# A change to a kernel

A Trainium2 kernel in Tile for eight cores. Each change is traced through the code before it is run; then its result is given, and at the end why.

## The inputs

From the reference program:

~~~python
D_MODEL = 1024
BATCH = 1
SEQ = 2048
DEPTH = 1
PLE_DIM = 256
HG_HEADS = 8
HG_KEY = 128
HG_VAL = 128
HG_KWIDTH = HG_HEADS * HG_KEY
HG_WIDTH = HG_HEADS * HG_VAL
HG_CHUNK = 64
S5_GROUP = 16
S5_WIDTH = 512
S5_GROUPS = S5_WIDTH // S5_GROUP
S5_STATE = 64
DT_MIN = 0.001
DT_MAX = 0.1
NORM_EPS = 1e-6
IN_SIZES = (HG_KWIDTH, HG_KWIDTH, HG_WIDTH, HG_WIDTH, S5_WIDTH, S5_WIDTH, D_MODEL, D_MODEL)
IN_COLS = HG_KWIDTH * 2 + HG_WIDTH * 2 + S5_WIDTH * 2 + D_MODEL * 2
kernel_name = "hybrid_hgrn2_s5_gated_block"
_drawn_inputs = setup_float32
def setup_float32(seed: int = 0) -> dict:
    key = jax.random.key(0)
    ks = jax.random.split(key, 24)
    n = lambda k, shape, scale: jax.random.normal(k, shape, jnp.float32) * scale
    L, G, N, C = DEPTH, S5_GROUPS, S5_STATE, S5_GROUP
    a_im_base = jnp.pi * jnp.arange(N, dtype=jnp.float32)
    return {
        "x": n(ks[0], (BATCH, SEQ, D_MODEL), 1.0),
        "p": n(ks[1], (DEPTH, BATCH, SEQ, PLE_DIM), 1.0),
        "norm_g": 1.0 + n(ks[2], (L, D_MODEL), 0.02),
        "w_in": n(ks[3], (L, D_MODEL, IN_COLS), D_MODEL ** -0.5),
        "hg_lb": n(ks[4], (DEPTH + 1, HG_KWIDTH), 0.1),
        "hg_norm_g": 1.0 + n(ks[5], (L, HG_WIDTH), 0.02),
        "w_o_hg": n(ks[6], (L, HG_WIDTH, D_MODEL), HG_WIDTH ** -0.5),
        "s5_a_re": -0.5 + n(ks[7], (L, G, N), 0.01),
        "s5_a_im": a_im_base[None, None, :] + n(ks[8], (L, G, N), 0.01),
        "s5_log_dt": jax.random.uniform(ks[9], (L, G), jnp.float32, math.log(DT_MIN), math.log(DT_MAX)),
        "s5_b_re": n(ks[10], (L, G, N, C), (2.0 * C) ** -0.5),
        "s5_b_im": n(ks[11], (L, G, N, C), (2.0 * C) ** -0.5),
        "s5_c_re": n(ks[12], (L, G, C, N), N ** -0.5),
        "s5_c_im": n(ks[13], (L, G, C, N), N ** -0.5),
        "s5_d": n(ks[14], (L, G, C), 1.0),
        "w_glu": n(ks[15], (L, S5_WIDTH, 2 * S5_WIDTH), S5_WIDTH ** -0.5),
        "b_glu": n(ks[16], (L, 2 * S5_WIDTH), 0.01),
        "w_o_s5": n(ks[17], (L, S5_WIDTH, D_MODEL), S5_WIDTH ** -0.5),
        "w_out": n(ks[18], (L, D_MODEL, D_MODEL), D_MODEL ** -0.5),
        "ple_norm_g": 1.0 + n(ks[19], (L, D_MODEL), 0.02),
        "w_ple": n(ks[20], (L, PLE_DIM, D_MODEL), PLE_DIM ** -0.5),
        "w_ple_gate": n(ks[21], (L, D_MODEL, D_MODEL), D_MODEL ** -0.5),
        "final_norm_g": 1.0 + n(ks[22], (D_MODEL,), 0.02),
    }
def setup_float32(seed=0):
    import zlib
    import numpy as np
    out = dict(_drawn_inputs(seed))
    spreads = {}
    factors = {'norm_g': 4.389,
     'hg_norm_g': 60.724,
     's5_a_re': 64.0,
     's5_a_im': 52.616,
     's5_log_dt': 53.472,
     's5_b_re': 64.0,
     's5_b_im': 64.0,
     's5_c_re': 64.0,
     's5_c_im': 64.0,
     'b_glu': 168.24,
     'ple_norm_g': 200.0,
     'final_norm_g': 22.472,
     'p': 3.542,
     'w_ple': 3.544,
     'w_ple_gate': 5.042}
    for name, (base, spread) in spreads.items():
        noise = np.random.default_rng([zlib.crc32(name.encode()), seed]).standard_normal(out[name].shape)
        drawn = base * np.exp(spread * noise) if base else spread * noise
        out[name] = __import__('jax').numpy.asarray(drawn.astype(out[name].dtype))
    for name, factor in factors.items():
        out[name] = (out[name] * factor).astype(out[name].dtype)
    return out
def setup_inputs():
    return {k: jnp.asarray(v).astype(jnp.bfloat16) for k, v in setup_float32(0).items()}
~~~

## The kernel

This version passes the check below.

~~~python
import math
from contextlib import ExitStack
import ml_dtypes
import numpy as np
import concourse.bass as bass
from concourse import mybir
BF = mybir.dt.bfloat16
F32 = mybir.dt.float32
U8 = mybir.dt.uint8
ALU = mybir.AluOpType
ACT = mybir.ActivationFunctionType
ds = bass.ds
AXES = ("core_a", "core_b", "hbm")
EPS = 1e-6
TWO_PI = 2.0 * math.pi
MAGIC = 12582912.0
GELU_C = math.sqrt(2.0 / math.pi)
MULT, ADD, SUB, MAX, MIN = ALU.mult, ALU.add, ALU.subtract, ALU.max, ALU.min
LOGEXP = "natural_log_exp_and_others"
CLAMP = 43.0
def input_shard_spec():
    return {
        "hg_lb": (None, AXES),
        "hg_norm_g": (None, AXES),
        "s5_a_re": (None, AXES, None),
        "s5_a_im": (None, AXES, None),
        "s5_log_dt": (None, AXES),
        "s5_b_re": (None, AXES, None, None),
        "s5_b_im": (None, AXES, None, None),
        "s5_c_re": (None, AXES, None, None),
        "s5_c_im": (None, AXES, None, None),
        "s5_d": (None, AXES, None),
    }
CF_KEEP, CF_RMASK, CF_EXPO, CF_IOT, CF_SGN, CF_N = 0, 64, 576, 592, 657, 660
def _consts(nc):
    bf = ml_dtypes.bfloat16
    cb = np.zeros((128, 256), np.float32)
    cb[:, 0:128] = np.eye(128)
    cb[:, 128:256] = 1.0
    s = np.arange(128) % 64
    t = np.arange(64)
    cf = np.zeros((128, CF_N), np.float32)
    cf[:, CF_KEEP : CF_KEEP + 64] = t[None, :] >= s[:, None]
    cf[:, CF_RMASK : CF_RMASK + 512] = np.arange(512) % 64 != 0
    cf[:, CF_EXPO : CF_EXPO + 16] = np.array([7, 6, 5, 4, 3, 2, 1, 0, 1, 2, 3, 4, 5, 6, 7, 8], np.float32)
    cf[:, CF_IOT : CF_IOT + 65] = np.arange(65)
    sg = np.ones(128, np.float32)
    sg[64:] = -1.0
    cf[:, CF_SGN] = sg
    cf[:, CF_SGN + 1] = -sg
    return nc.inline_tensor(cb.astype(bf), name="cst_b"), nc.inline_tensor(cf, name="cst_f")
def kernel(tc, ins, outs):
    nc = tc.nc
    V, G, S, T, Q = nc.vector, nc.gpsimd, nc.scalar, nc.tensor, nc.sync
    cbd, cfd = _consts(nc)
    pid = nc.partition_id()
    GROUPS = [list(range(8))]
    x = ins["x"][0]
    w_in = ins["w_in"][0].rearrange("(k p) n -> p k n", p=128)
    out = outs[0][0]
    def tt(eng, o, a, b, op):
        eng.tensor_tensor(o, a, b, op)
    def sigm(dst, src, tmp, scale=-1.0):
        S.activation(tmp, src, ACT.Exp, scale=scale)
        S.activation(tmp, tmp, ACT.Ln, bias=1.0)
        S.activation(dst, tmp, ACT.Exp, scale=-1.0)
    with ExitStack() as es:
        cp = es.enter_context(tc.sbuf_pool(name="cp", bufs=1))
        ps = es.enter_context(tc.psum_pool(name="ps", bufs=2))
        def PS(tag, shape=(128, 512), dt=F32, name=None):
            return ps.tile(list(shape), dt, name=name or tag, tag=tag)
        S.preload_act_table_set(LOGEXP)
        cb = cp.tile([128, 256], BF, name="cb")
        cf = cp.tile([128, CF_N], F32, name="cf")
        ident = cb[:, 0:128]
        ones = cb[:, 128:256]
        keep = cf[:, CF_KEEP : CF_KEEP + 64]
        rmask = cf[:, CF_RMASK : CF_RMASK + 512]
        expo = cf[:, CF_EXPO : CF_EXPO + 16]
        iot = cf[:, CF_IOT : CF_IOT + 65]
        sgn = cf[:, CF_SGN : CF_SGN + 1]
        nsgn = cf[:, CF_SGN + 1 : CF_SGN + 2]
        wh = cp.tile([128, 8, 576], BF, name="wh")
        xT = [cp.tile([128, 8, 512], BF, name=f"xT{b}", tag=f"xT{b}") for b in range(4)]
        def load_wh(dst, src, n):
            Q.dma_start(wh[:, :, dst : dst + n], w_in[:, :, ds(pid * n + src, n)])
        def load_x(b):
            Q.dma_start_transpose(xT[b][:], x[512 * b : 512 * b + 512, :])
        vg_raw = cp.tile([8, 128], BF, name="vg_raw")
        vec_raw = cp.tile([48, 128], BF, name="vec_raw")
        G.memset(vec_raw[:], 0.0)
        G.dma_start(vg_raw[:, :], ins["norm_g"][0].rearrange("(k p) -> k p", p=128))
        G.dma_start(cb[:], cbd[:, :])
        G.dma_start(vec_raw[25:27, :], ins["hg_lb"][:, :])
        G.dma_start(vec_raw[32:36, 0:64], ins["s5_a_re"][0])
        G.dma_start(vec_raw[36:40, 0:64], ins["s5_a_im"][0])
        G.dma_start(vec_raw[24:25, :], ins["hg_norm_g"][:, :])
        G.dma_start(vec_raw[8:16, :], ins["ple_norm_g"][0].rearrange("(k p) -> k p", p=128))
        G.dma_start(vec_raw[16:24, :], ins["b_glu"][0].rearrange("(k p) -> k p", p=128))
        G.dma_start(vec_raw[40:48, :], ins["final_norm_g"][:].rearrange("(k p) -> k p", p=128))
        ldt_b = cp.tile([128, 4], BF, name="ldt_b")
        G.dma_start(ldt_b[:], ins["s5_log_dt"][0].partition_broadcast(128))
        B1b = cp.tile([128, 4, 16], BF, name="B1b")
        G.dma_start(B1b[0:64], ins["s5_b_re"][0].rearrange("g n c -> n g c"))
        G.dma_start(B1b[64:128], ins["s5_b_im"][0].rearrange("g n c -> n g c"))
        Cr = cp.tile([64, 2, 128], BF, name="Cr")
        G.dma_start(Cr[:, 0, 0:64], ins["s5_c_re"][0].rearrange("g c n -> (g c) n"))
        G.dma_start(Cr[:, 0, 64:128], ins["s5_c_im"][0].rearrange("g c n -> (g c) n"))
        Db = cp.tile([128, 1], BF, name="Db")
        G.dma_start(Db[0:64, :], ins["s5_d"][0].rearrange("g (c u) -> (g c) u", u=1))
        load_wh(0, 1024, 128)
        load_x(0)
        load_wh(128, 0, 128)
        load_wh(256, 2048, 128)
        Q.dma_start(cf[:], cfd[:, :])
        load_wh(512, 4096, 64)
        load_wh(384, 3072, 128)
        for b in range(1, 4):
            load_x(b)
        pn = cp.tile([64, 4, 256], BF, name="pn")
        Q.dma_start(pn[:], ins["p"][0, 0].rearrange("(b r) d -> r b d", b=4)[ds(pid * 64, 64)])
        vec = cp.tile([128, 8], F32, name="vec")
        pv = PS("ph", (128, 64), BF, name="pv")
        T.transpose(pv[:, 0:8], vg_raw[:, :], ident[0:8, 0:8])
        V.tensor_copy(vec[:], pv[:, 0:8])
        for lo, hi in ((0, 256), (256, 576)):
            for k in range(8):
                V.tensor_scalar(wh[:, k, lo:hi], wh[:, k, lo:hi], vec[:, k : k + 1], None, MULT)
        V.tensor_copy(vec_raw[32:40, 64:128], vec_raw[32:40, 0:64])
        pv2 = PS("ph", (128, 64), BF, name="pv2")
        T.transpose(pv2[:, 0:48], vec_raw[:, :], ident[0:48, 0:48])
        vec2 = cp.tile([128, 48], F32, name="vec2")
        V.tensor_copy(vec2[:], pv2[:, 0:48])
        plg = vec2[:, 8:16]
        bglu = vec2[:, 16:24]
        hgg = vec2[:, 24:25]
        are = vec2[:, 32:36]
        aim = vec2[:, 36:40]
        fgv = vec2[:, 40:48]
        lbt = cp.tile([128, 4], F32, name="lbt")
        V.tensor_tensor(lbt[:, 0:1], vec2[:, 25:26], vec2[:, 26:27], SUB)
        V.tensor_scalar(lbt[:, 0:1], lbt[:, 0:1], 40.0, -40.0, MIN, MAX)
        S.activation(lbt[:, 1:2], lbt[:, 0:1], ACT.Exp)
        S.activation(lbt[:, 2:3], lbt[:, 0:1], ACT.Exp, scale=-1.0)
        S.activation(lbt[:, 1:3], lbt[:, 1:3], ACT.Ln, bias=1.0)
        lb = cp.tile([128, 1], F32, name="lb")
        S.activation(lb[:], lbt[:, 2:3], ACT.Exp, scale=-1.0)
        ln1mlb = cp.tile([128, 1], F32, name="ln1mlb")
        V.tensor_scalar(ln1mlb[:], lbt[:, 1:2], -1.0, None, MULT)
        epsd = cp.tile([128, 1], F32, name="epsd")
        V.memset(epsd[:], EPS)
        oTs = [cp.tile([128, 8, 64], BF, name=f"oT{b}") for b in range(4)]
        yss = [cp.tile([128, 8, 32], BF, name=f"ysr{b}") for b in range(4)]
        keep8 = cp.tile([128, 4, 64], U8, name="keep8")
        V.tensor_copy(keep8[:], keep.unsqueeze(1).to_broadcast([128, 4, 64]))
        scTs = []
        for i in range(2):
            t = cp.tile([128, 4, 128], BF, name=f"scT{i}")
            G.memset(t[:], 0.0)
            scTs.append(t)
        st = cp.tile([128, 128], F32, name="st")
        G.memset(st[:], 0.0)
        gcar = cp.tile([128, 4], F32, name="gcar")
        G.memset(gcar[:], 0.0)
        wk = es.enter_context(tc.sbuf_pool(name="wk", bufs=1))
        cd = es.enter_context(tc.sbuf_pool(name="cd", bufs=2))
        BL = [dict() for _ in range(4)]
        def stage_a(b):
            d_ = BL[b]
            X = xT[b]
            hl = wk.tile([128, 512], F32, name="hl")
            rb = wk.tile([128, 512], F32, name="rb", bufs=2)
            prb = PS("pj", name="prb")
            for q in range(4):
                sqx = wk.tile([128, 2, 512], BF, name="sqx", bufs=2)
                Xq = X[:, 2 * q : 2 * q + 2, :]
                if q % 2 == 0:
                    S.activation(sqx[:], Xq, ACT.Square)
                else:
                    tt(V, sqx[:], Xq, Xq, MULT)
                for k in range(2):
                    T.matmul(prb[:], ones, sqx[:, k, :], start=(q == 0 and k == 0), stop=(q == 3 and k == 1))
            def proj(c0, n, name):
                p = PS("pj", (n, 512), name=name)
                for k in range(8):
                    T.matmul(p[:], wh[:, k, c0 : c0 + n], X[:, k, :], start=(k == 0), stop=(k == 7))
                return p
            S.activation(hl[:], prb[:], ACT.Ln, scale=1.0 / 1024, bias=epsd[:])
            S.activation(rb[:], hl[:], ACT.Exp, scale=-0.5)
            pf = proj(0, 128, "pf")
            fs = wk.tile([128, 512], F32, name="fs")
            tt(V, fs[:], pf[:], rb[:], MULT)
            V.tensor_scalar(fs[:], fs[:], -CLAMP, None, MAX)
            e = wk.tile([128, 512], F32, name="e")
            S.activation(e[:], fs[:], ACT.Exp, scale=-1.0)
            l1 = wk.tile([128, 512], F32, name="l1")
            S.activation(l1[:], e[:], ACT.Ln, scale=lb[:], bias=1.0)
            S.activation(e[:], e[:], ACT.Ln, bias=1.0)
            tt(V, l1[:], l1[:], e[:], SUB)
            V.scalar_tensor_tensor(fs[:], hl[:], 0.5, fs[:], MULT, ADD)
            tt(G, fs[:], fs[:], e[:], ADD)
            bb = wk.tile([128, 512], F32, name="bb")
            V.tensor_tensor_scan(bb[:], rmask, l1[:], 0.0, MULT, ADD)
            b3 = bb[:].rearrange("p (n t) -> p n t", t=64)
            sc9 = wk.tile([128, 9], F32, name="sc9", bufs=2)
            tt(V, sc9[:, 1:9], b3[:, :, 63], b3[:, :, 31], SUB)
            tt(V, sc9[:, 1:8], sc9[:, 1:8], b3[:, 1:8, 31], ADD)
            V.tensor_copy(sc9[:, 0:1], b3[:, 0:1, 31])
            S.activation(sc9[:], sc9[:], ACT.Exp)
            d = l1
            V.tensor_tensor(d[:].rearrange("p (n t) -> p n t", t=64), b3, b3[:, :, 31:32].to_broadcast([128, 8, 64]), SUB)
            e1 = wk.tile([128, 512], BF, name="e1")
            S.activation(e1[:], d[:], ACT.Exp)
            tt(G, fs[:], fs[:], d[:], ADD)
            km = wk.tile([128, 512], BF, name="km", bufs=2)
            S.activation(km[:], fs[:], ACT.Exp, scale=-1.0, bias=ln1mlb[:])
            pq = proj(128, 128, "pq")
            qm = wk.tile([128, 512], BF, name="qm", bufs=2)
            tt(V, qm[:], pq[:], rb[:], MULT)
            tt(V, qm[:], qm[:], e1[:], MULT)
            piv = PS("pj", (128, 4, 128), name="piv")
            for j in range(4):
                for k in range(8):
                    T.matmul(piv[:, j, :], X[:, k, 128 * j : 128 * j + 128], wh[:, k, 256:384], start=(k == 0), stop=(k == 7))
            iv = wk.tile([128, 4, 128], BF, name="iv", bufs=2)
            S.copy(iv[:], piv[:])
            pus = proj(512, 64, "pus")
            ud = wk.tile([128, 4, 64], BF, name="ud", bufs=2)
            pu4 = pus[:].rearrange("p (n j o) -> p o j n", j=4, o=2)
            rb4 = rb[:].rearrange("p (n j o) -> p o j n", j=4, o=2)
            for o in range(2):
                V.tensor_tensor(ud[64 * o : 64 * o + 64], pu4[:, o], rb4[64 * o : 64 * o + 64, o], MULT)
            pg = proj(384, 128, "pg")
            gv = wk.tile([128, 512], BF, name="gv")
            tt(V, gv[:], pg[:], rb[:], MULT)
            sg = wk.tile([128, 512], BF, name="sg", bufs=2)
            gx = wk.tile([128, 512], F32, name="gx")
            V.tensor_scalar(gx[:], gv[:], -CLAMP, None, MAX)
            sigm(sg[:], gx[:], gx[:])
            tt(G, sg[:], sg[:], gv[:], MULT)
            xo = cd.tile([128, 8, 64], BF, name="xo", bufs=4)
            G.tensor_copy(xo[:], X[:, :, ds(pid * 64, 64)])
            uo = cd.tile([128, 8, 64], BF, name="uo", bufs=4)
            tt(G, uo[:], xo[:], vec[:].unsqueeze(2).to_broadcast([128, 8, 64]), MULT)
            tt(G, uo[:], uo[:], rb[:, ds(pid * 64, 64)].unsqueeze(1).to_broadcast([128, 8, 64]), MULT)
            d_.update(km=km, qm=qm, iv=iv, sc9=sc9, sg=sg, ud=ud, xo=xo, uo=uo)
        def stage_h(b):
            d_ = BL[b]
            km, qm, iv, sc9, sg = (d_[n] for n in ("km", "qm", "iv", "sc9", "sg"))
            pk = PS("ph", (128, 4, 128), BF, name="pk")
            for p in range(4):
                T.transpose(pk[:, p, :], km[:, 128 * p : 128 * p + 128], ident)
            kT = wk.tile([128, 4, 128], BF, name="kT")
            S.copy(kT[:], pk[:])
            psc = PS("ph", (128, 4, 128), name="psc")
            for p in range(4):
                T.matmul(psc[:, p, :], km[:, 128 * p : 128 * p + 128], qm[:, 128 * p : 128 * p + 128], start=True, stop=True)
            scT = scTs[b % 2]
            for h in range(2):
                hp = slice(64 * h, 64 * h + 64)
                V.copy_predicated(scT[hp, :, hp], keep8[hp], psc[hp, :, hp])
            U = [PS("pu", (128, 4, 128), name="U") for _ in range(2)]
            for n in range(8):
                hp = slice(64 * (n % 2), 64 * (n % 2) + 64)
                T.matmul(U[n % 2][:, n // 2, :], kT[hp, n // 2, :], iv[hp, n // 2, :], start=True, stop=True)
            Z = wk.tile([128, 9, 128], F32, name="Z")
            Ab = wk.tile([128, 8, 128], BF, name="Ab")
            V.tensor_scalar(Z[:, 0, :], st[:], sc9[:, 0:1], None, MULT)
            G.tensor_copy(Ab[:, 0, :], Z[:, 0, :])
            tt(V, Z[:, 1, :], Z[:, 0, :], U[0][:, 0, :], ADD)
            for n in range(1, 8):
                V.scalar_tensor_tensor(Z[:, n + 1, :], Z[:, n, :], sc9[:, n : n + 1], U[n % 2][:, n // 2, :], MULT, ADD)
            for lo, hi in ((1, 4), (4, 8)):
                tt(G, Ab[:, lo:hi, :], Z[:, lo:hi, :], sc9[:, lo:hi].unsqueeze(2).to_broadcast([128, hi - lo, 128]), MULT)
            V.tensor_scalar(st[:], Z[:, 8, :], sc9[:, 8:9], None, MULT)
            po = PS("ph", (128, 512), name="po")
            for p in range(4):
                c0 = 128 * p
                T.matmul(po[:, c0 : c0 + 128], iv[:, p, :], scT[:, p, :], start=True, stop=False, skip_group_check=True)
                for h in range(2):
                    n = 2 * p + h
                    T.matmul(po[:, c0 + 64 * h : c0 + 64 * h + 64], Ab[:, n, :], qm[:, 64 * n : 64 * n + 64], start=False, stop=(h == 1), skip_group_check=True)
            sq = wk.tile([128, 512], BF, name="sq")
            S.activation(sq[:], po[:], ACT.Square)
            og = wk.tile([128, 512], BF, name="og", bufs=2)
            pss = PS("pu", name="pss")
            T.matmul(pss[:], ones, sq[:], start=True, stop=True)
            rr = wk.tile([128, 512], BF, name="rr")
            lr_ = wk.tile([128, 512], F32, name="lr_", tag="gx")
            S.activation(lr_[:], pss[:], ACT.Ln, scale=1.0 / 128, bias=epsd[:])
            S.activation(rr[:], lr_[:], ACT.Exp, scale=-0.5)
            V.scalar_tensor_tensor(og[:], po[:], hgg, rr[:], MULT, MULT)
            tt(V, og[:], og[:], sg[:], MULT)
            inc = cc.remote_dma_broadcast_einops(
                oTs[b][:],
                og[:].rearrange("p (s i) -> p s i", s=8),
                remote_sem=cc.sems[3 * b],
                rearrange="R p S f -> S p R f",
            )
            cc.wait_inc(cc.sems[3 * b], inc, acquire=[oTs[b][:]])
        def stage_s(b):
            d_ = BL[b]
            ud = d_["ud"]
            pxx = PS("ph", (128, 4, 64), name="pxx")
            for g in range(4):
                for j in range(4):
                    T.matmul(pxx[:, g, :], P1[:, g, j, :], ud[:, j, :], start=(j == 0), stop=(j == 3))
            m1 = wk.tile([128, 4, 65], F32, name="m1")
            m2 = wk.tile([128, 4, 64], F32, name="m2")
            i1 = slice(1, 65)
            i0 = slice(0, 64)
            tt(V, m1[:, :, 1:65], pxx[:], CS[:, 0, :, i1], MULT)
            tt(V, m2[0:64], pxx[64:128], CS[0:64, 1, :, i1], MULT)
            tt(V, m2[64:128], pxx[0:64], CS[64:128, 1, :, i1], MULT)
            tt(G, m1[:, :, 1:65], m1[:, :, 1:65], m2[:], ADD)
            V.tensor_copy(m1[:, :, 0], gcar[:])
            gg = wk.tile([128, 4, 65], F32, name="gg")
            V.tensor_tensor_scan(gg[:].rearrange("p g m -> p (g m)"), rho[:].rearrange("p g m -> p (g m)"), m1[:].rearrange("p g m -> p (g m)"), 0.0, MULT, ADD)
            gt = wk.tile([128, 4], F32, name="gt")
            tt(V, gcar[:], gg[:, :, 64], CS[:, 0, :, 64], MULT)
            tt(V, gt[0:64], gg[64:128, :, 64], CS[64:128, 1, :, 64], MULT)
            tt(V, gt[64:128], gg[0:64, :, 64], CS[0:64, 1, :, 64], MULT)
            tt(V, gcar[:], gcar[:], gt[:], ADD)
            gc_ = wk.tile([128, 4, 64], BF, name="gc_")
            gs_ = wk.tile([128, 4, 64], BF, name="gs_")
            tt(G, gc_[:], gg[:, :, 0:64], CS[:, 0, :, i0], MULT)
            tt(G, gs_[:], gg[:, :, 0:64], CS[:, 1, :, i0], MULT)
            py = PS("ph", (128, 4, 64), name="py")
            for j in range(4):
                for jj in range(j + 1):
                    T.matmul(py[:, j, :], Tm[:, j - jj, :], ud[:, jj, :], start=(jj == 0), stop=False)
                for g in range(4):
                    T.matmul(py[:, j, :], Oz[:, g, j].rearrange(fz), gc_[:, g, :], start=False, stop=False)
                    T.matmul(py[:, j, :], Opz[:, g, j].rearrange(fz), gs_[:, g, :], start=False, stop=(g == 3))
            y = wk.tile([128, 256], F32, name="y")
            pyf = py[:].rearrange("p j m -> p (j m)")
            S.copy(y[:], pyf)
            y2 = wk.tile([128, 256], F32, name="y2")
            S.activation(y2[:], pyf, ACT.Square)
            V.tensor_scalar(y2[:], y2[:], 0.044715, 1.0, MULT, ADD)
            tt(V, y2[:], y2[:], y[:], MULT)
            V.tensor_scalar(y2[:], y2[:], 40.0, -20.0, MIN, MAX)
            sigm(y2[:], y2[:], y2[:], scale=-2.0 * GELU_C)
            yg = wk.tile([128, 8, 4, 8], BF, name="yg", bufs=2)
            V.tensor_tensor(
                yg[:].rearrange("p r j n -> p j r n"),
                y[:].rearrange("p (j r n) -> p j r n", j=4, r=8),
                y2[:].rearrange("p (j r n) -> p j r n", j=4, r=8),
                MULT,
            )
            inc = cc.remote_dma_broadcast_einops(
                yss[b][:],
                yg[:].rearrange("p r j n -> p r (j n)"),
                remote_sem=cc.sems[3 * b + 1],
                rearrange="R p S f -> S p R f",
            )
            cc.wait_inc(cc.sems[3 * b + 1], inc, acquire=[yss[b][:]])
        def stage_c(b):
            d_ = BL[b]
            uo = d_["uo"]
            sgt = cd.tile([128, 2, 8, 64], BF, name="sgt", bufs=4)
            for hh in range(2):
                p = PS("pf", (128, 8, 64), name="pgt")
                for m in range(8):
                    for k in range(8):
                        T.matmul(p[:, m, :], wgs[k // 4][:, k % 4, 1024 * hh + 128 * m : 1024 * hh + 128 * m + 128], uo[:, k, :], start=(k == 0), stop=(k == 7))
                tmp = cd.tile([128, 8, 64], F32, name="ctmp")
                V.tensor_scalar(tmp[:], p[:], -CLAMP, None, MAX)
                sigm(sgt[:, hh], tmp[:], tmp[:])
            sz = cd.tile([128, 4, 64], BF, name="sz", bufs=4)
            p = PS("pf", (128, 4, 64), name="pz")
            for m in range(4):
                for k in range(8):
                    T.matmul(p[:, m, :], wz[:, k, 128 * m : 128 * m + 128], uo[:, k, :], start=(k == 0), stop=(k == 7))
            tmp = cd.tile([128, 4, 64], F32, name="ztmp", bufs=1)
            V.tensor_scalar(tmp[:], p[:], -CLAMP, None, MAX)
            sigm(tmp[:], tmp[:], tmp[:])
            tt(V, sz[:], tmp[:], p[:], MULT)
            pt_ = PS("pf", (128, 2, 64), BF, name="ppt")
            for k in range(2):
                T.transpose(pt_[:, k, :], pn[:, b, 128 * k : 128 * k + 128], ident[0:64, 0:64])
            pT = cd.tile([128, 2, 64], BF, name="pT")
            V.tensor_copy(pT[:], pt_[:])
            pe = cd.tile([128, 8, 64], BF, name="pe", bufs=4)
            p = PS("pf", (128, 8, 64), name="ppe")
            for m in range(8):
                for k in range(2):
                    T.matmul(p[:, m, :], wple[:, k, 128 * m : 128 * m + 128], pT[:, k, :], start=(k == 0), stop=(k == 1))
            S.copy(pe[:], p[:])
            d_.update(sgt=sgt, sz=sz, pe=pe)
        def rstd_rows(sq, tag):
            p = PS(tag, (128, 64), name="pst")
            for k in range(8):
                T.matmul(p[:], ones, sq[:, k, :], start=(k == 0), stop=(k == 7))
            r = cd.tile([128, 64], F32, name="rrow")
            S.activation(r[:], p[:], ACT.Ln, scale=1.0 / 1024, bias=epsd[:])
            S.activation(r[:], r[:], ACT.Exp, scale=-0.5)
            return r
        def stage_d(b):
            d_ = BL[b]
            sgt, sz, pe, xo = (d_[n] for n in ("sgt", "sz", "pe", "xo"))
            ysP = cd.tile([128, 4, 64], BF, name="ysP")
            for c2 in range(2):
                for o in range(2):
                    V.tensor_copy(
                        ysP[64 * c2 : 64 * c2 + 64].rearrange("p k (n j o) -> p o k j n", j=4, o=2)[:, o],
                        yss[b][64 * o : 64 * o + 64].rearrange("p (k c) (j n) -> p c k j n", c=2, j=4)[:, c2],
                    )
            pab = PS("pf", (128, 8, 64), name="pab")
            for m in range(8):
                for k in range(4):
                    T.matmul(pab[:, m, :], wglu[:, k, 128 * m : 128 * m + 128], ysP[:, k, :], start=(k == 0), stop=(k == 3))
            gb = wk.tile([128, 8, 64], F32, name="gb", tag="bb")
            tt(V, gb[:], pab[:], bglu.unsqueeze(2).to_broadcast([128, 8, 64]), ADD)
            sgl = wk.tile([128, 4, 64], F32, name="sgl", tag="y" if b % 2 else "y2")
            V.tensor_scalar(sgl[:], gb[:, 4:8], -CLAMP, None, MAX)
            sigm(sgl[:], sgl[:], sgl[:])
            tt(V, sgl[:], sgl[:], sz[:], MULT)
            ys2 = cd.tile([128, 4, 64], BF, name="ys2")
            tt(V, ys2[:], gb[:, 0:4], sgl[:], MULT)
            py5 = PS("pf", (128, 8, 64), name="py5")
            for m in range(8):
                for k in range(4):
                    T.matmul(py5[:, m, :], ws5[:, k, 128 * m : 128 * m + 128], ys2[:, k, :], start=(k == 0), stop=(k == 3))
            m5 = wk.tile([128, 8, 64], BF, name="m5", tag="sg", bufs=2)
            tt(V, m5[:], py5[:], sgt[:, 1], MULT)
            pyh = PS("pj", (128, 8, 64), name="pyh")
            for m in range(8):
                for k in range(8):
                    T.matmul(pyh[:, m, :], whgs[k // 4][:, k % 4, 128 * m : 128 * m + 128], oTs[b][:, k, :], start=(k == 0), stop=(k == 7))
            mg = wk.tile([128, 8, 64], BF, name="mg", tag="qm", bufs=2)
            tt(V, mg[:], pyh[:], sgt[:, 0], MULT)
            tt(V, mg[:], mg[:], m5[:], ADD)
            pwo = PS("ph", (128, 8, 64), name="pwo")
            for m in range(8):
                for k in range(8):
                    T.matmul(pwo[:, m, :], wo[:, k, 128 * m : 128 * m + 128], mg[:, k, :], start=(k == 0), stop=(k == 7))
            h = wk.tile([128, 8, 64], F32, name="h", tag="rb", bufs=2)
            tt(V, h[:], pwo[:], xo[:], ADD)
            hg = wk.tile([128, 8, 64], BF, name="hg", tag="km", bufs=2)
            tt(V, hg[:], h[:], plg.unsqueeze(2).to_broadcast([128, 8, 64]), MULT)
            sqh = wk.tile([128, 8, 64], BF, name="sqh", tag="og", bufs=2)
            S.activation(sqh[:], h[:], ACT.Square)
            r1 = rstd_rows(sqh, "pu")
            pga = PS("pj", (128, 8, 64), name="pga")
            for m in range(8):
                for k in range(8):
                    T.matmul(pga[:, m, :], wpg[:, k, 128 * m : 128 * m + 128], hg[:, k, :], start=(k == 0), stop=(k == 7))
            tmp = cd.tile([128, 8, 64], F32, name="gtmp", tag="ctmp")
            tt(V, tmp[:], pga[:], r1[:].unsqueeze(1).to_broadcast([128, 8, 64]), MULT)
            V.tensor_scalar(tmp[:], tmp[:], -CLAMP, None, MAX)
            sigm(tmp[:], tmp[:], tmp[:])
            tt(G, tmp[:], tmp[:], pe[:], MULT)
            tt(V, h[:], h[:], tmp[:], ADD)
            S.activation(sqh[:], h[:], ACT.Square)
            r2 = rstd_rows(sqh, "pu")
            tt(V, h[:], h[:], r2[:].unsqueeze(1).to_broadcast([128, 8, 64]), MULT)
            oc_ = wk.tile([128, 8, 64], BF, name="oc_", tag="iv", bufs=2)
            tt(V, oc_[:], h[:], fgv.unsqueeze(2).to_broadcast([128, 8, 64]), MULT)
            pot = PS("ph", (64, 8, 128), BF, name="pot")
            for k in range(8):
                T.transpose(pot[:, k, :], oc_[:, k, :], ident)
            orow = wk.tile([64, 1024], BF, name="orow", tag="hl" if b % 2 else "fs")
            S.copy(orow[:], pot[:].rearrange("p k d -> p (k d)"))
            inc = cc.remote_dma_broadcast_einops(gath[b], orow[:], remote_sem=cc.sems[3 * b + 2], repeat="R p f -> S R p f")
            cc.wait_inc(cc.sems[3 * b + 2], inc, acquire=[gath[b]])
            Q.dma_start(out[512 * b : 512 * b + 512, :].rearrange("(r i) d -> r i d", i=64), gath[b])
        stage_a(0)
        sps = ExitStack()
        sp = sps.enter_context(tc.sbuf_pool(name="sp", bufs=1))
        dt_ = sp.tile([128, 4], F32, name="dt_")
        S.activation(dt_[:], ldt_b[:], ACT.Exp)
        adt = sp.tile([128, 4], F32, name="adt")
        th = sp.tile([128, 4], F32, name="th")
        tt(V, adt[:], are, dt_[:], MULT)
        tt(V, th[:], aim, dt_[:], MULT)
        def reduce_angle(t, tmp):
            V.tensor_scalar(tmp, t, 1.0 / TWO_PI, MAGIC, MULT, ADD)
            V.tensor_scalar(tmp, tmp, MAGIC, -TWO_PI, SUB, MULT)
            V.tensor_tensor(t, t, tmp, ADD)
            V.tensor_scalar(t, t, 3.1415925, -3.1415925, MIN, MAX)
        pw = sp.tile([128, 4, 16], F32, name="pw")
        SC = cp.tile([128, 648], F32, name="SC")
        ang = SC[:, 0:128].rearrange("p (a g k) -> p a g k", a=2, g=4)
        CS = SC[:, 128:648].rearrange("p (a g k) -> p a g k", a=2, g=4)
        angt = sp.tile([128, 2, 4, 16], F32, name="angt")
        eb = expo.unsqueeze(1).to_broadcast([128, 4, 16])
        tt(V, pw[:], eb, adt[:].unsqueeze(2).to_broadcast([128, 4, 16]), MULT)
        tt(V, ang[:, 1], eb, th[:].unsqueeze(2).to_broadcast([128, 4, 16]), MULT)
        V.tensor_scalar(ang[:, 0], ang[:, 1], math.pi / 2, None, ADD)
        fl = "p a g k -> p (a g k)"
        reduce_angle(ang.rearrange(fl), angt[:].rearrange(fl))
        th8 = sp.tile([128, 4], F32, name="th8")
        th8t = sp.tile([128, 4], F32, name="th8t")
        V.tensor_scalar(th8[:], th[:], 8.0, None, MULT)
        reduce_angle(th8[:], th8t[:])
        cst = sp.tile([128, 2, 4, 65], F32, name="cst")
        tt(V, CS[:, 1], iot.unsqueeze(1).to_broadcast([128, 4, 65]), th8[:].unsqueeze(2).to_broadcast([128, 4, 65]), MULT)
        V.tensor_scalar(CS[:, 0], CS[:, 1], math.pi / 2, None, ADD)
        reduce_angle(CS.rearrange(fl), cst[:].rearrange(fl))
        rho = cp.tile([128, 4, 65], F32, name="rho")
        r8 = sp.tile([128, 4], F32, name="r8")
        S.activation(r8[:], adt[:], ACT.Exp, scale=8.0)
        S.activation(pw[:], pw[:], ACT.Exp)
        S.activation(SC[:], SC[:], ACT.Sin)
        tc.keep_in_program_order(S.preload_act_table_set(LOGEXP))
        G.tensor_scalar(CS[:, 1], CS[:, 1], sgn, 1.0, MULT, MULT)
        G.memset(rho[:], 0.0)
        G.tensor_copy(rho[:, :, 1:65], r8[:].unsqueeze(2).to_broadcast([128, 4, 64]))
        tt(V, ang[:, 0], ang[:, 0], pw[:], MULT)
        tt(V, ang[:, 1], ang[:, 1], pw[:], MULT)
        pr, pi = ang[:, 0], ang[:, 1]
        lr, li = ang[:, 0, :, 8], ang[:, 1, :, 8]
        sm = sp.tile([128, 8, 4], F32, name="sm")
        nr, den, sr, si, t0 = (sm[:, i] for i in range(5))
        V.tensor_scalar(nr, lr, -1.0, None, ADD)
        tt(V, den, are, are, MULT)
        tt(V, t0, aim, aim, MULT)
        tt(V, den, den, t0, ADD)
        V.reciprocal(den, den)
        tt(V, sr, nr, are, MULT)
        tt(V, t0, li, aim, MULT)
        tt(V, sr, sr, t0, ADD)
        tt(V, sr, sr, den, MULT)
        tt(V, si, li, are, MULT)
        tt(V, t0, nr, aim, MULT)
        tt(V, si, si, t0, SUB)
        tt(V, si, si, den, MULT)
        B1 = sp.tile([128, 4, 16], F32, name="B1")
        B2 = sp.tile([128, 4, 16], F32, name="B2")
        V.tensor_copy(B1[:], B1b[:])
        V.tensor_scalar(B2[0:64], B1b[64:128], -1.0, None, MULT)
        V.tensor_copy(B2[64:128], B1b[0:64])
        sm3 = lambda a: a.unsqueeze(2).to_broadcast([128, 4, 16])
        BB1 = sp.tile([128, 4, 16], F32, name="BB1")
        BB2 = sp.tile([128, 4, 16], F32, name="BB2")
        bt = sp.tile([128, 4, 16], F32, name="bt")
        tt(V, BB1[:], B1[:], sm3(sr), MULT)
        tt(V, bt[:], B2[:], sm3(si), MULT)
        tt(V, BB1[:], BB1[:], bt[:], ADD)
        tt(V, BB2[:], B2[:], sm3(sr), MULT)
        tt(V, bt[:], B1[:], sm3(si), MULT)
        tt(V, BB2[:], BB2[:], bt[:], SUB)
        C1 = sp.tile([128, 4, 16], F32, name="C1")
        C2 = sp.tile([128, 4, 16], F32, name="C2")
        V.tensor_copy(Cr[:, 1, 0:64], Cr[:, 0, 64:128])
        V.tensor_copy(Cr[:, 1, 64:128], Cr[:, 0, 0:64])
        V.tensor_copy(Db[64:128, :], Db[0:64, :])
        pc = PS("ph", (128, 2, 64), BF, name="pc")
        T.transpose(pc[:, 0, :], Cr[:, 0, :], ident[0:64, 0:64])
        T.transpose(pc[:, 1, :], Cr[:, 1, :], ident[0:64, 0:64])
        gc = "p g c -> p (g c)"
        V.tensor_scalar(C1[:].rearrange(gc), pc[:, 0, :], sgn, None, MULT)
        V.tensor_scalar(C2[:].rearrange(gc), pc[:, 1, :], -1.0, None, MULT)
        C1s = sp.tile([128, 4, 16], F32, name="C1s")
        C2s = sp.tile([128, 4, 16], F32, name="C2s")
        V.tensor_copy(C1s[:].rearrange(gc), pc[:, 0, :])
        V.tensor_scalar(C2s[:].rearrange(gc), pc[:, 1, :], nsgn, None, MULT)
        def outer(o, pwr, m):
            for g in range(4):
                V.tensor_tensor(
                    o[:, g],
                    pwr[:, g].unsqueeze(2).to_broadcast([128, 8, 16]),
                    m[:, g].unsqueeze(1).to_broadcast([128, 8, 16]),
                    MULT,
                )
        Wzt = cp.tile([128, 2560], BF, name="Wzt", tag="wz")
        Wz = Wzt[:, 0:2048].rearrange("p (g j o h c) -> p g j o h c", g=4, j=4, o=2, h=4)
        Wz0 = Wzt[:, 2048:2560].rearrange("p (g o h c) -> p g o h c", g=4, o=2, h=4)
        Oz = cp.tile([128, 4, 4, 2, 4, 16], BF, name="Oz")
        Opz = cp.tile([128, 4, 4, 2, 4, 16], BF, name="Opz")
        Cz = sp.tile([128, 4, 4, 16], BF, name="Cz")
        for t in (Wzt, Oz, Opz, Cz):
            G.memset(t[:], 0.0)
        oab = cp.tile([128, 2, 4, 8, 16], F32, name="oab", tag="wg0")
        oa, ob = oab[:, 0], oab[:, 1]
        def place(dst, a, b, op):
            for g in range(4):
                V.tensor_tensor(
                    dst[:, g, :, :, g, :].rearrange("p j o c -> p (j o) c"),
                    a[:, g],
                    b[:, g],
                    op,
                )
        outer(oa, pr[:, :, 0:8], BB1)
        outer(ob, pi[:, :, 0:8], BB2)
        place(Wz, oa, ob, ADD)
        for g in range(4):
            V.tensor_copy(Wz0[:, g, 0, g, :], Wz[:, g, 3, 1, g, :])
            V.tensor_copy(Cz[:, g, g, :], C1[:, g])
        outer(oa, pr[:, :, 8:16], C1)
        outer(ob, pi[:, :, 8:16], C2)
        place(Oz, oa, ob, ADD)
        outer(oa, pr[:, :, 8:16], C2s)
        outer(ob, pi[:, :, 8:16], C1s)
        place(Opz, oa, ob, SUB)
        P1 = cp.tile([128, 4, 4, 128], BF, name="P1")
        for g in range(4):
            pp = PS("ph", (128, 4, 128), BF, name="pp")
            for j in range(4):
                T.transpose(pp[:, j, :], Wz[:, g, j].rearrange("p o g c -> p (o g c)"), ident)
            V.tensor_copy(P1[:, g], pp[:])
        Tm = cp.tile([128, 4, 128], BF, name="Tm")
        pt = PS("ph", (128, 4, 128), F32, name="pt")
        fz = "p o g c -> p (o g c)"
        for g in range(4):
            T.matmul(pt[:, 0, 0:64], Wz0[:, g].rearrange(fz), Cz[:, g].rearrange(gc), start=(g == 0), stop=(g == 3))
        for g in range(4):
            T.matmul(pt[:, 0, 64:128], Wz[:, g, 3].rearrange(fz), Cz[:, g].rearrange(gc), start=(g == 0), stop=(g == 3))
        for dlt in range(1, 4):
            for g in range(4):
                T.matmul(pt[:, dlt, :], Wz[:, g, 3].rearrange(fz), Oz[:, g, dlt - 1].rearrange(fz), start=(g == 0), stop=(g == 3))
        Df = sp.tile([128, 1], F32, name="Df")
        V.tensor_copy(Df[:], Db[:])
        dgt = sp.tile([128, 128], F32, name="dgt")
        V.tensor_scalar(dgt[:], ident, Df[:], None, MULT)
        V.tensor_tensor(Tm[:, 0, :], pt[:, 0, :], dgt[:], ADD)
        V.tensor_copy(Tm[:, 1:4, :], pt[:, 1:4, :])
        sps.close()
        wgs = []
        for i in range(2):
            t = cp.tile([128, 4, 2048], BF, name=f"wg{i}", tag=f"wg{i}")
            for q in range(2):
                Q.dma_start(t[:, 2 * q : 2 * q + 2, :], w_in[:, 4 * i + 2 * q : 4 * i + 2 * q + 2, 5120:7168])
            wgs.append(t)
        wz = cp.tile([128, 8, 512], BF, name="wz", tag="wz")
        Q.dma_start(wz[:], w_in[:, :, 4608:5120])
        wple = cp.tile([128, 2, 1024], BF, name="wple")
        Q.dma_start(wple[:], ins["w_ple"][0].rearrange("(k p) n -> p k n", p=128))
        stage_a(1)
        V.tensor_copy(yss[0][:, 0, 0:8], xT[3][:, 0, 0:8])
        gath = nc.dram_tensor("gath", [4, 8, 64, 1024], BF, kind="Internal")
        cc = es.enter_context(
            tc.collective(
                replica_groups=GROUPS,
                shared_outs=[t[:] for t in oTs] + [t[:] for t in yss] + [gath[:, :, :, :]],
                sems=12,
            )
        )
        stage_h(0)
        stage_s(0)
        stage_a(2)
        stage_h(1)
        stage_s(1)
        stage_a(3)
        whgs = []
        for i in range(2):
            t = cp.tile([128, 4, 1024], BF, name=f"whg{i}", tag=f"xT{i}")
            Q.dma_start(t[:], ins["w_o_hg"][0][512 * i : 512 * i + 512].rearrange("(k p) n -> p k n", p=128))
            whgs.append(t)
        stage_h(2)
        stage_s(2)
        stage_h(3)
        stage_s(3)
        for b in range(4):
            stage_c(b)
        wglu = cp.tile([128, 4, 1024], BF, name="wglu", tag="xT2")
        Q.dma_start(wglu[:], ins["w_glu"][0].rearrange("(k p) n -> p k n", p=128))
        ws5 = cp.tile([128, 4, 1024], BF, name="ws5", tag="xT3")
        Q.dma_start(ws5[:], ins["w_o_s5"][0].rearrange("(k p) n -> p k n", p=128))
        wo = cp.tile([128, 8, 1024], BF, name="wo", tag="wg0")
        wpg = cp.tile([128, 8, 1024], BF, name="wpg", tag="wg1")
        for t, n in ((wo, "w_out"), (wpg, "w_ple_gate")):
            for q in range(2):
                Q.dma_start(t[:, 4 * q : 4 * q + 4], ins[n][0][512 * q : 512 * q + 512].rearrange("(k p) n -> p k n", p=128))
        for b in range(4):
            stage_d(b)
~~~

## The check

Each version is built for the chip and then run in the instruction-level simulator with its race detector on. The run must end, and the outputs must be finite and agree with the reference within bounds. A version can fail by a data race, a semaphore race, a deadlock, NaN or inf, wrong values, a read of memory that it has not written, or a refusal by the build. The simulator fills memory that was never written with NaN and refuses most reads of bytes that still belong to an earlier tile. Tile gives a tile its slot at its first write; tiles of one tag take their slots in the order in which the code first writes them, while other ready work may be reordered; a deadlock over slots is found when the kernel is built.

## Change 1, to the kernel above

~~~diff
--- before.py
+++ after.py
@@ -18,6 +18,7 @@
 MULT, ADD, SUB, MAX, MIN = ALU.mult, ALU.add, ALU.subtract, ALU.max, ALU.min
 LOGEXP = "natural_log_exp_and_others"
 CLAMP = 43.0
+EMAX = 1e18
 def input_shard_spec():
     return {
         "hg_lb": (None, AXES),
@@ -60,8 +61,10 @@
     out = outs[0][0]
     def tt(eng, o, a, b, op):
         eng.tensor_tensor(o, a, b, op)
-    def sigm(dst, src, tmp, scale=-1.0):
+    def sigm(dst, src, tmp, scale=-1.0, clamp=True):
         S.activation(tmp, src, ACT.Exp, scale=scale)
+        if clamp:
+            V.tensor_scalar(tmp, tmp, EMAX, None, MIN)
         S.activation(tmp, tmp, ACT.Ln, bias=1.0)
         S.activation(dst, tmp, ACT.Exp, scale=-1.0)
     with ExitStack() as es:
@@ -69,7 +72,6 @@
         ps = es.enter_context(tc.psum_pool(name="ps", bufs=2))
         def PS(tag, shape=(128, 512), dt=F32, name=None):
             return ps.tile(list(shape), dt, name=name or tag, tag=tag)
-        S.preload_act_table_set(LOGEXP)
         cb = cp.tile([128, 256], BF, name="cb")
         cf = cp.tile([128, CF_N], F32, name="cf")
         ident = cb[:, 0:128]
@@ -88,16 +90,13 @@
             Q.dma_start_transpose(xT[b][:], x[512 * b : 512 * b + 512, :])
         vg_raw = cp.tile([8, 128], BF, name="vg_raw")
         vec_raw = cp.tile([48, 128], BF, name="vec_raw")
+        S.dma_start(vg_raw[:, :], ins["norm_g"][0].rearrange("(k p) -> k p", p=128))
+        S.dma_start(cb[:], cbd[:, :])
+        S.preload_act_table_set(LOGEXP)
         G.memset(vec_raw[:], 0.0)
-        G.dma_start(vg_raw[:, :], ins["norm_g"][0].rearrange("(k p) -> k p", p=128))
-        G.dma_start(cb[:], cbd[:, :])
         G.dma_start(vec_raw[25:27, :], ins["hg_lb"][:, :])
         G.dma_start(vec_raw[32:36, 0:64], ins["s5_a_re"][0])
         G.dma_start(vec_raw[36:40, 0:64], ins["s5_a_im"][0])
-        G.dma_start(vec_raw[24:25, :], ins["hg_norm_g"][:, :])
-        G.dma_start(vec_raw[8:16, :], ins["ple_norm_g"][0].rearrange("(k p) -> k p", p=128))
-        G.dma_start(vec_raw[16:24, :], ins["b_glu"][0].rearrange("(k p) -> k p", p=128))
-        G.dma_start(vec_raw[40:48, :], ins["final_norm_g"][:].rearrange("(k p) -> k p", p=128))
         ldt_b = cp.tile([128, 4], BF, name="ldt_b")
         G.dma_start(ldt_b[:], ins["s5_log_dt"][0].partition_broadcast(128))
         B1b = cp.tile([128, 4, 16], BF, name="B1b")
@@ -108,8 +107,12 @@
         G.dma_start(Cr[:, 0, 64:128], ins["s5_c_im"][0].rearrange("g c n -> (g c) n"))
         Db = cp.tile([128, 1], BF, name="Db")
         G.dma_start(Db[0:64, :], ins["s5_d"][0].rearrange("g (c u) -> (g c) u", u=1))
+        G.dma_start(vec_raw[24:25, :], ins["hg_norm_g"][:, :])
+        G.dma_start(vec_raw[8:16, :], ins["ple_norm_g"][0].rearrange("(k p) -> k p", p=128))
+        G.dma_start(vec_raw[16:24, :], ins["b_glu"][0].rearrange("(k p) -> k p", p=128))
+        G.dma_start(vec_raw[40:48, :], ins["final_norm_g"][:].rearrange("(k p) -> k p", p=128))
+        load_x(0)
         load_wh(0, 1024, 128)
-        load_x(0)
         load_wh(128, 0, 128)
         load_wh(256, 2048, 128)
         Q.dma_start(cf[:], cfd[:, :])
@@ -174,7 +177,7 @@
             for q in range(4):
                 sqx = wk.tile([128, 2, 512], BF, name="sqx", bufs=2)
                 Xq = X[:, 2 * q : 2 * q + 2, :]
-                if q % 2 == 0:
+                if b > 0 or q % 2 == 0:
                     S.activation(sqx[:], Xq, ACT.Square)
                 else:
                     tt(V, sqx[:], Xq, Xq, MULT)
@@ -211,13 +214,13 @@
             V.tensor_tensor(d[:].rearrange("p (n t) -> p n t", t=64), b3, b3[:, :, 31:32].to_broadcast([128, 8, 64]), SUB)
             e1 = wk.tile([128, 512], BF, name="e1")
             S.activation(e1[:], d[:], ACT.Exp)
+            tt(G, e1[:], e1[:], rb[:], MULT)
             tt(G, fs[:], fs[:], d[:], ADD)
             km = wk.tile([128, 512], BF, name="km", bufs=2)
             S.activation(km[:], fs[:], ACT.Exp, scale=-1.0, bias=ln1mlb[:])
             pq = proj(128, 128, "pq")
             qm = wk.tile([128, 512], BF, name="qm", bufs=2)
-            tt(V, qm[:], pq[:], rb[:], MULT)
-            tt(V, qm[:], qm[:], e1[:], MULT)
+            tt(V, qm[:], pq[:], e1[:], MULT)
             piv = PS("pj", (128, 4, 128), name="piv")
             for j in range(4):
                 for k in range(8):
@@ -235,8 +238,7 @@
             tt(V, gv[:], pg[:], rb[:], MULT)
             sg = wk.tile([128, 512], BF, name="sg", bufs=2)
             gx = wk.tile([128, 512], F32, name="gx")
-            V.tensor_scalar(gx[:], gv[:], -CLAMP, None, MAX)
-            sigm(sg[:], gx[:], gx[:])
+            sigm(sg[:], gv[:], gx[:])
             tt(G, sg[:], sg[:], gv[:], MULT)
             xo = cd.tile([128, 8, 64], BF, name="xo", bufs=4)
             G.tensor_copy(xo[:], X[:, :, ds(pid * 64, 64)])
@@ -340,7 +342,7 @@
             V.tensor_scalar(y2[:], y2[:], 0.044715, 1.0, MULT, ADD)
             tt(V, y2[:], y2[:], y[:], MULT)
             V.tensor_scalar(y2[:], y2[:], 40.0, -20.0, MIN, MAX)
-            sigm(y2[:], y2[:], y2[:], scale=-2.0 * GELU_C)
+            sigm(y2[:], y2[:], y2[:], scale=-2.0 * GELU_C, clamp=False)
             yg = wk.tile([128, 8, 4, 8], BF, name="yg", bufs=2)
             V.tensor_tensor(
                 yg[:].rearrange("p r j n -> p j r n"),
@@ -365,16 +367,14 @@
                     for k in range(8):
                         T.matmul(p[:, m, :], wgs[k // 4][:, k % 4, 1024 * hh + 128 * m : 1024 * hh + 128 * m + 128], uo[:, k, :], start=(k == 0), stop=(k == 7))
                 tmp = cd.tile([128, 8, 64], F32, name="ctmp")
-                V.tensor_scalar(tmp[:], p[:], -CLAMP, None, MAX)
-                sigm(sgt[:, hh], tmp[:], tmp[:])
+                sigm(sgt[:, hh], p[:], tmp[:])
             sz = cd.tile([128, 4, 64], BF, name="sz", bufs=4)
             p = PS("pf", (128, 4, 64), name="pz")
             for m in range(4):
                 for k in range(8):
                     T.matmul(p[:, m, :], wz[:, k, 128 * m : 128 * m + 128], uo[:, k, :], start=(k == 0), stop=(k == 7))
             tmp = cd.tile([128, 4, 64], F32, name="ztmp", bufs=1)
-            V.tensor_scalar(tmp[:], p[:], -CLAMP, None, MAX)
-            sigm(tmp[:], tmp[:], tmp[:])
+            sigm(tmp[:], p[:], tmp[:])
             tt(V, sz[:], tmp[:], p[:], MULT)
             pt_ = PS("pf", (128, 2, 64), BF, name="ppt")
             for k in range(2):
@@ -396,9 +396,9 @@
             S.activation(r[:], p[:], ACT.Ln, scale=1.0 / 1024, bias=epsd[:])
             S.activation(r[:], r[:], ACT.Exp, scale=-0.5)
             return r
-        def stage_d(b):
+        def stage_d1(b):
             d_ = BL[b]
-            sgt, sz, pe, xo = (d_[n] for n in ("sgt", "sz", "pe", "xo"))
+            sgt, sz = (d_[n] for n in ("sgt", "sz"))
             ysP = cd.tile([128, 4, 64], BF, name="ysP")
             for c2 in range(2):
                 for o in range(2):
@@ -413,8 +413,7 @@
             gb = wk.tile([128, 8, 64], F32, name="gb", tag="bb")
             tt(V, gb[:], pab[:], bglu.unsqueeze(2).to_broadcast([128, 8, 64]), ADD)
             sgl = wk.tile([128, 4, 64], F32, name="sgl", tag="y" if b % 2 else "y2")
-            V.tensor_scalar(sgl[:], gb[:, 4:8], -CLAMP, None, MAX)
-            sigm(sgl[:], sgl[:], sgl[:])
+            sigm(sgl[:], gb[:, 4:8], sgl[:])
             tt(V, sgl[:], sgl[:], sz[:], MULT)
             ys2 = cd.tile([128, 4, 64], BF, name="ys2")
             tt(V, ys2[:], gb[:, 0:4], sgl[:], MULT)
@@ -424,6 +423,10 @@
                     T.matmul(py5[:, m, :], ws5[:, k, 128 * m : 128 * m + 128], ys2[:, k, :], start=(k == 0), stop=(k == 3))
             m5 = wk.tile([128, 8, 64], BF, name="m5", tag="sg", bufs=2)
             tt(V, m5[:], py5[:], sgt[:, 1], MULT)
+            d_["m5"] = m5
+        def stage_d2(b):
+            d_ = BL[b]
+            sgt, xo, m5 = (d_[n] for n in ("sgt", "xo", "m5"))
             pyh = PS("pj", (128, 8, 64), name="pyh")
             for m in range(8):
                 for k in range(8):
@@ -442,13 +445,16 @@
             sqh = wk.tile([128, 8, 64], BF, name="sqh", tag="og", bufs=2)
             S.activation(sqh[:], h[:], ACT.Square)
             r1 = rstd_rows(sqh, "pu")
+            d_.update(h=h, hg=hg, sqh=sqh, r1=r1)
+        def stage_d3(b):
+            d_ = BL[b]
+            h, hg, sqh, r1, pe = (d_[n] for n in ("h", "hg", "sqh", "r1", "pe"))
             pga = PS("pj", (128, 8, 64), name="pga")
             for m in range(8):
                 for k in range(8):
                     T.matmul(pga[:, m, :], wpg[:, k, 128 * m : 128 * m + 128], hg[:, k, :], start=(k == 0), stop=(k == 7))
             tmp = cd.tile([128, 8, 64], F32, name="gtmp", tag="ctmp")
             tt(V, tmp[:], pga[:], r1[:].unsqueeze(1).to_broadcast([128, 8, 64]), MULT)
-            V.tensor_scalar(tmp[:], tmp[:], -CLAMP, None, MAX)
             sigm(tmp[:], tmp[:], tmp[:])
             tt(G, tmp[:], tmp[:], pe[:], MULT)
             tt(V, h[:], h[:], tmp[:], ADD)
@@ -663,5 +669,6 @@
         for t, n in ((wo, "w_out"), (wpg, "w_ple_gate")):
             for q in range(2):
                 Q.dma_start(t[:, 4 * q : 4 * q + 4], ins[n][0][512 * q : 512 * q + 512].rearrange("(k p) n -> p k n", p=128))
-        for b in range(4):
-            stage_d(b)
+        D1, D2, D3 = stage_d1, stage_d2, stage_d3
+        for fn, b in ((D1, 0), (D1, 1), (D2, 0), (D1, 2), (D2, 1), (D3, 0), (D1, 3), (D2, 2), (D3, 1), (D2, 3), (D3, 2), (D3, 3)):
+            fn(b)
~~~

### Trace

1. Hunks in diff order.
 - `EMAX = 1e18`: a new constant.
 - `sigm`: gains `clamp=True` and a Vector MIN on `tmp` between Exp and Ln.
 - The preload moves below two DMAs.
 - `vg_raw` and `cb` loads move from `G` to `S`.
 - Four `vec_raw` loads move after `Db`.
 - `load_x(0)` goes before the first `load_wh`.
 - `sqx` squares all run on Scalar for b > 0.
 - `e1` is multiplied by `rb` on GpSimd; `qm` becomes one Vector product.
 - Input clamps leave `gx`, both `ctmp`/`ztmp` sites, `sgl` and `gtmp`; the `y2` site passes `clamp=False`.
 - `stage_d` splits into D1/D2/D3 with `m5, h, hg, sqh, r1` passed through `BL[b]`. Tags involved: `sg, rb, km, og, rrow, pf, pj, ph, pu`.
 - The last loop becomes a skewed list of 12 calls.

2. Start-up loads. `S.dma_start(vg_raw...)` and `S.dma_start(cb[:], cbd[:, :])` are plain bf16-to-bf16 copies. The Trainium skill's DMA page allows plain transfers from ACT as HWDGE; casts and accumulates need GpSimd. `cbd` is built with `cb.astype(bf)`, so there is no cast. The first reader is `T.transpose(pv[:, 0:8], vg_raw[:, :], ident[0:8, 0:8])`, which Tile makes wait on both writes. Closed.

3. Does any `vec_raw` load now land before the memset? `G.memset(vec_raw[:], 0.0)` is still traced before every `vec_raw` DMA, and the second transpose is traced after all of them. Rows 8 to 48 are written under the same name before `pv2` reads them. Closed.

4. `load_x(0)` is the only kind of transpose and stays on `Q`, so there is one transposing stream. The remote broadcasts are traced after the inputs, as before: `yss[0]` receives a copy from `xT[3]`, itself the last transpose target, before the collective opens. That line is unchanged.

5. `e1` and `qm`. `tt(G, e1[:], e1[:], rb[:], MULT)` reads and writes SBUF only, so GpSimd is legal. `rb` was written by Scalar earlier in the same stage. `tt(V, qm[:], pq[:], e1[:], MULT)` has one PSUM input, within the Vector limit of one. The product is still pq·rb·exp(d), with the bf16 rounding of `e1` times `rb` before the last product instead of that of `pq` times `rb`. `rb` is still read by `fs`, `rb4`, `gv` and `uo`. Closed.

6. `sqx` for b > 0: Square on Scalar writes the same two-slot tile, and the matmuls read it. Same shape, same values. Closed.

7. Operands of the new `sigm` calls. `sigm(sgt[:, hh], p[:], tmp[:])` reads PSUM fp32 on Scalar, writing an SBUF tile; legal. `sigm(tmp[:], p[:], tmp[:])` leaves `p` alive for the next product. `gb[:, 4:8]` and `sgl` are both [128,4,64]. `gx` is first written by the Exp, before the MIN reads it. The MIN has the same two-operand form as the removed MAX. Closed as to legality.

8. The split. Call order: D1(0), D1(1), D2(0), D1(2), D2(1), D3(0), D1(3), D2(2), D3(1), D2(3), D3(2), D3(3).
 - `m5`, tag `sg`, two slots: m5_0 and m5_1 live; m5_2 comes after D2(0) has used m5_0; m5_3 after D2(1). Fits.
 - `h`, `hg`, `sqh`, two slots each: blocks 0 and 1 live; block 2 is first written in D2(2), after D3(0). Block 3 comes after D3(1). Fits.

9. Does `rrow` with two slots deadlock? First writes: r1_0, r1_1, r2_0, r1_2, r2_1, r1_3, r2_2, r2_3. In D3(0), r1_0 is last read by `tt(V, tmp[:], pga[:], r1[:]...)`, before r2_0 is written. r2_0 is last read inside D3(0). At D2(2), r1_1 is live and one slot is free for r1_2. If slots were strictly alternating, r1_2 would want the slot of r1_1; its release needs only `pga` of block 1 and one Vector op, neither of which needs r1_2. D3(1) then frees r1_1 before r2_1, and r2_1 before r1_3. No cycle.

10. PSUM: `pf` carries `pab, py5`; `pj` carries `pyh, pga`; `ph` carries `pwo, pot`; `pu` carries `pst`. Each is consumed within its own stage, two slots each, eight banks in total as before. `bb`, `y`, `y2` tiles are finished within D1; `orow`, `oc_`, `gtmp` within D3. `gath[b]` semaphores 3b+2 are used once per block, in block order. Closed.

11. Magnitudes at each removed input clamp: can `S.activation(tmp, src, ACT.Exp, scale=scale)` overflow? fp32 overflows above about 88.7.
 - `gv`, `pgt`, `pz`: normalised x times `norm_g` (about 4.389) times `w_in` of scale 1024^-0.5 gives a spread near 4.4; extremes are near 25. exp(25) is about 7e10, finite.
 - `gb`: `s5_log_dt` times 53.472 lies between about -369 and -123, so `dt_` underflows to zero or near it and y is close to D·u. With `w_glu` at 512^-0.5 and `b_glu` spread about 1.7, values are of order several units. Finite.

12. The `gtmp` site. `hg` is h times `plg`, where `ple_norm_g` is (1 + 0.02n)·200. `w_ple_gate` has scale 1024^-0.5 times 5.042. `tmp = pga * r1` is then RMS-normalised h times 200 through those weights, a spread near 200·5.042 = 1008. Nearly half of the elements lie below -88.7. The removed line `V.tensor_scalar(tmp[:], tmp[:], -CLAMP, None, MAX)` held them at -43, so Exp gave at most about 4.7e18. Now `sigm(tmp[:], tmp[:], tmp[:])` takes Exp of arguments such as 1000 and writes inf to `tmp` in SBUF for a large share of the elements, in all four blocks.

13. What follows that inf? `V.tensor_scalar(tmp, tmp, EMAX, None, MIN)` gives min(inf, 1e18) = 1e18; Ln(1 + 1e18) is about 41.4; Exp(-41.4) is about 1e-18. Times `pe` that is negligible, as the old 2e-19 was. The output itself would stay finite and right. So the inf exists only on the way: one Scalar instruction writes it and one Vector instruction removes it. No NaN forms, as MIN with inf makes none.

14. Does an intermediate inf fail the run? The printed text says the outputs must be finite and that a version fails by "NaN or inf"; the forecast class names one that turns up on the way. Whether the simulator tests each instruction's result is not printed, and the Trainium skill does not say. In the passing code every Exp feeding a sigmoid had a bounded argument, so no such inf arose there.

15. Weighing. Slots, operands, order and values close in steps 2 to 11. The one certain new event is the overflow at the ple gate, met first in D3(0), on every schedule and every core. If results are tested as instructions write them, it stops there; if only the outputs are tested, the MIN repairs it and the version passes. The forecast leans to the former.

Verdict before the run: it produces NaN or inf (chance of passing: 45 in 100).

### Result

The version produced NaN or inf.

~~~text
concourse.bass_interp.WorkerFailure: Worker process crashed during simulation: 1 (exit code 1), 3 (exit code 1), 5 (exit code 1), 6 (exit code 1), 7 (exit code 1), 8 (exit code 1)
Worker 1 raised bass_rust.NonfiniteError: dt.float32@gtmp_3039_set:[[512, 128], [1, 512]]_acted has 30298 nonfinite elements, 46.2310791015625%
(The other workers' errors are in this exception's `raised`, and on stderr.)
~~~

## Trying a fix

Step 12 found it: worker 1 reports 30298 of the 512 x 128 elements of `gtmp` nonfinite, 46.23 percent, the share that a spread near 1008 puts below -88.7. The input clamp must return here; `sigm`'s MIN acts only after Exp has written inf.

~~~diff
--- before.py
+++ after.py
@@ -456,4 +456,5 @@
             tmp = cd.tile([128, 8, 64], F32, name="gtmp", tag="ctmp")
             tt(V, tmp[:], pga[:], r1[:].unsqueeze(1).to_broadcast([128, 8, 64]), MULT)
+            V.tensor_scalar(tmp[:], tmp[:], -CLAMP, None, MAX)
             sigm(tmp[:], tmp[:], tmp[:])
             tt(G, tmp[:], tmp[:], pe[:], MULT)
~~~

With `tmp` at -43 or more, Exp writes at most about 4.7e18, and MIN, Ln and the second Exp stay finite. The other sites without an input clamp have spreads of only several units, far from 88.7. The added line works in place, so it takes no slot or bank. The remaining risk is a fault in the skewed D1, D2, D3 order that the early stop hid; the slot counts of steps 8 to 10 speak against it. Chance of passing: 89 in 100.

The patched version passed the check.

The pass confirms that the bound before the Exp at the ple gate ends the failure, in the simulator, not on a chip. It cures the fault for the check. It gives up one part of the change, the removed clamp at this site, where `sigm`'s MIN now follows as well. The `gv`, `pgt`, `pz` and `gb` sites still have no input clamp and rest on the magnitudes of these inputs.

## Why change 1 failed

The deciding rule comes from the message: the simulator rejects a nonfinite result as the activation writes it, not only in the outputs. Before the change the MAX with `-CLAMP` in front of `sigm` kept the Exp of the gate finite. By step 13's arithmetic the MIN would have left the output finite. What a chip does at these instructions was not run; here the checker alone objects.

On a chip. Only the checker objects to this; by the code and the pages no harm to the result on a chip follows (not run).

The trace in hindsight. The forecast was right. Step 12 decided it, with a spread near 1008 and "Nearly half of the elements lie below -88.7". Steps 14 and 15 left open whether each instruction's result is tested, and leaned on a guess; the message settles that an activation's is. That it stopped in D3(0) is likely: the message names `gtmp` but no block. Steps 8 to 10, on slots and banks of the split stages, also hold in the patched version, which leaves those lines alone; its pass supports them in the simulator.

To carry over. When a clamp is moved from an exponential's input to its output, compute the argument's spread from the input scales at every call site; this check rejects the inf even though the next instruction would clip it.
